# A change to a kernel

A Trainium2 kernel in raw Bass. Each change is traced through the code before it is run; then its result is given, and at the end why.

## The inputs

From the reference program:

~~~python
D_MODEL = 1024
BATCH = 1
SEQ = 1024
DEPTH = 1
DEC_BATCH = 8
DEC_SEQ = 4
PAST_LEN = 2048
PAGE_SIZE = 128
EXPAND = 2
D_MIX = EXPAND * D_MODEL
D_ATTN = D_MIX // 2
D_CONV = D_MIX - D_ATTN
HEAD_DIM = 64
N_HEADS = D_ATTN // HEAD_DIM
N_KV = 2
HPG = N_HEADS // N_KV
D_KV = N_KV * HEAD_DIM
BLK = 64
N_SEL = 16
WINDOW = 512
CMP_HID = 2 * HEAD_DIM
CONV_W = 3
N_BUCKETS = 32
MAX_DIST = 128
Q_BLOCK = 128
EPS = 1e-6
NEG = -1e30
PROJ_SIZES = (D_ATTN, D_KV, D_KV, D_KV, D_KV, D_KV, D_KV, 3 * N_HEADS, D_CONV, D_CONV, D_CONV, D_MIX)
D_IN = sum(PROJ_SIZES)
kernel_name = "hymba_nsa_shortconv_adaln_step"
_drawn_inputs = setup_inputs
def setup_inputs(seed: int = 0) -> dict:
    key = jax.random.key(seed)
    ks = jax.random.split(key, 32)
    n_pages = PAST_LEN // PAGE_SIZE
    n_used = DEC_BATCH * n_pages
    n_pool = n_used + n_used // 4
    win_buf = min(WINDOW, PAST_LEN)
    def nrm(k, shape, s=1.0):
        return s * jax.random.normal(k, shape, jnp.float32)
    page_table = jax.random.permutation(ks[0], n_pool)[:n_used].reshape(DEC_BATCH, n_pages).astype(jnp.int32)
    kv_page = (DEPTH, n_pool, PAGE_SIZE, N_KV, HEAD_DIM)
    kv_win = (DEPTH, DEC_BATCH, win_buf, N_KV, HEAD_DIM)
    return {
        "x_prompt": nrm(ks[1], (BATCH, SEQ, D_MODEL)),
        "x_sample": nrm(ks[2], (DEC_BATCH, DEC_SEQ, D_MODEL)),
        "cache_k_cmp": nrm(ks[3], kv_page),
        "cache_v_cmp": nrm(ks[4], kv_page),
        "cache_k_slc": nrm(ks[5], kv_page),
        "cache_v_slc": nrm(ks[6], kv_page),
        "cache_k_win": nrm(ks[7], kv_win),
        "cache_v_win": nrm(ks[8], kv_win),
        "state_conv": nrm(ks[9], (DEPTH, DEC_BATCH, CONV_W - 1, D_CONV)),
        "page_table": page_table,
        "c_prompt": nrm(ks[10], (BATCH, D_MODEL)),
        "c_sample": nrm(ks[11], (DEC_BATCH, D_MODEL)),
        "ada_w": nrm(ks[12], (DEPTH, D_MODEL, 3 * D_MODEL), 0.5 * D_MODEL ** -0.5),
        "ada_b": nrm(ks[13], (DEPTH, 3 * D_MODEL), 0.02),
        "norm_g": 1.0 + nrm(ks[14], (DEPTH, D_MODEL), 0.02),
        "w_in": nrm(ks[15], (DEPTH, D_MODEL, D_IN), D_MODEL ** -0.5),
        "cmp_pe_k": nrm(ks[16], (DEPTH, BLK, HEAD_DIM), 0.1),
        "cmp_w1_k": nrm(ks[17], (DEPTH, BLK * HEAD_DIM, CMP_HID), (BLK * HEAD_DIM) ** -0.5),
        "cmp_w2_k": nrm(ks[18], (DEPTH, CMP_HID, HEAD_DIM), CMP_HID ** -0.5),
        "cmp_pe_v": nrm(ks[19], (DEPTH, BLK, HEAD_DIM), 0.1),
        "cmp_w1_v": nrm(ks[20], (DEPTH, BLK * HEAD_DIM, CMP_HID), (BLK * HEAD_DIM) ** -0.5),
        "cmp_w2_v": nrm(ks[21], (DEPTH, CMP_HID, HEAD_DIM), CMP_HID ** -0.5),
        "conv_w": nrm(ks[22], (DEPTH, CONV_W, D_CONV), 0.5),
        "w_out": nrm(ks[23], (DEPTH, D_MIX, D_MODEL), D_MIX ** -0.5),
        "rel_bias": nrm(ks[24], (N_BUCKETS, N_HEADS), 0.5),
        "final_g": 1.0 + nrm(ks[25], (D_MODEL,), 0.02),
    }
def setup_inputs(seed=0):
    import zlib
    import numpy as np
    out = dict(_drawn_inputs(seed))
    spreads = {}
    factors = {'cache_k_cmp': 4.714,
     'cache_v_cmp': 3.38,
     'cache_k_slc': 7.066,
     'cache_v_slc': 6.008,
     'cmp_pe_k': 8.0,
     'cmp_pe_v': 8.0,
     'rel_bias': 3.376,
     'final_g': 2.803}
    for name, (base, spread) in spreads.items():
        noise = np.random.default_rng([zlib.crc32(name.encode()), seed]).standard_normal(out[name].shape)
        drawn = base * np.exp(spread * noise) if base else spread * noise
        out[name] = __import__('jax').numpy.asarray(drawn.astype(out[name].dtype))
    for name, factor in factors.items():
        out[name] = (out[name] * factor).astype(out[name].dtype)
    return out
~~~

## The kernel

This version passes the check below. Parts that the changes do not touch are left out, as marked.

~~~python
from contextlib import ExitStack
import concourse.bass as bass
from concourse import mybir
ALU = mybir.AluOpType
ACT = mybir.ActivationFunctionType
AX = mybir.AxisListType
F32 = mybir.dt.float32
F32R = mybir.dt.float32r
I32 = mybir.dt.int32
P = 128
D = 1024
S = 1024
NB, TS = 8, 4
# ... lines 14 to 16 left out
NTT = S // P + 1
CH = TOK // 3
PAST, PAGE, WIN, BLK = 2048, 128, 512, 64
NH, NG, HD = 16, 2, 64
HPG = NH // NG
DKV = NG * HD
NPT = 16
NPB = S // BLK
NSB = PAST // BLK
# ... lines 26 to 32 left out
C_KC, C_VC, C_KS, C_VS, C_KW, C_VW, C_G = (i * DKV for i in range(7))
CC, HC, BC, ZC, ZA, QQ = range(6)
# ... lines 35 to 41 stand in the diff
          final_g, k_ident, k_stack2, k_group, k_before, k_row, k_cmpd, k_edge, k_wedge, k_any,
          y_prompt, y_sample, p_kc, p_vc, p_ks, p_vs, p_kw, p_vw, p_cv,
# ... lines 44 to 47 left out
    def sb(name, shape, dt=F32, cx=None):
        return (cx or ctx).enter_context(nc.sbuf_tensor(name, shape, dt))
    def sem(name):
        return ctx.enter_context(nc.semaphore(name))
# ... lines 52 to 54 left out
        return bass.AP(ap.tensor, off, [list(x) for x in dims])
    def f32(ap):
        return ap.bitcast(F32)
    with ctx:
        PS = ctx.enter_context(nc.psum_tensor("PS", [P, 8, 512], F32))
# ... lines 60 to 65 left out
        ident = sb("ident", [P, P])
        gate = sb("gate", [9, D])
        qs = sb("qs", [P, 8, SAMP])
        vcol = sb("vcol", [P, 8, 29])
# ... lines 70 to 75 stand in the diff
        pgs = sb("pgs", [P, NB], I32)
        sg = sb("sg", [P, NTT, 3 * NH])
        kcs = sb("kcs", [P, NB * NSB])
        vcs = sb("vcs", [NSB, NB, DKV])
        kcp = sb("kcp", [P, NG, 2 * NPB], F32R)
        vcp = sb("vcp", [P, NG, P], F32R)
# ... lines 82 to 103 left out
        ssq = sb("ssq", [P, NTT], cx=c0)
        ms = sb("ms", [P, NTT], cx=c0)
        rms = sb("rms", [P, NTT], cx=c0)
# ... lines 107 to 129 left out
        tailr = sb("tailr", [18, D], cx=c2)
# ... lines 131 to 140 stand in the diff
        c4 = ExitStack()
        ksh, ksl, kwh, kwl = (sb(n, [P, NG, S], F32R, c4) for n in ("ksh", "ksl", "kwh", "kwl"))
        vsx, vwx = (sb(n, [P, 8, NG, P], F32R, c4) for n in ("vsx", "vwx"))
        near = sb("near", [P, NH, 2 * P], F32R, c4)
        edge = sb("edge", [P, P], cx=c4)
        edger = sb("edger", [P, P], F32R, c4)
# ... lines 147 to 155 stand in the diff
        rrec = sb("rrec", [P, 3, 8], cx=c4)
        rg = sb("rg", [P, 3, 8], cx=c4)
        qb = [sb(f"qb{i}", [P, 4, P], F32R, c4) for i in range(4)]
        pth = [sb(f"pth{i}", [P, 512], F32R, c4) for i in range(2)]
        ptl = [sb(f"ptl{i}", [P, 512], F32R, c4) for i in range(2)]
# ... lines 161 to 166 stand in the diff
        grp = sb("grp", [P, P], cx=c5)
        before = sb("before", [P, NSB, NSB], cx=c5)
# ... lines 169 to 209 left out
        yf = sb("yf", [P, D], cx=c6)
        yo = sb("yo", [P, D], cx=c6)
        s6 = sb("s6", [P, 4], cx=c6)
        c6.close()
        const_ld, c_ld, row_st, rel_ld = sem("const_ld"), sem("c_ld"), sem("row_st"), sem("rel_ld")
        adaw_ld = [sem(f"adaw_ld{i}") for i in range(2)]
# ... lines 216 to 222 stand in the diff
        w_hi, w_lo, p2_mm = sem("w_hi"), sem("w_lo"), sem("p2_mm")
        p2_ev = [sem(f"p2_ev{i}") for i in range(2)]
        q_hi, y_rdy, tail_rdy, tail_t, tail_ev = (sem(n) for n in
            ("q_hi", "y_rdy", "tail_rdy", "tail_t", "tail_ev"))
        ych_st, zab_st, q_st = sem("ych_st"), sem("zab_st"), sem("q_st")
        tb_mm, tb_ev, tb_rel = sem("tb_mm"), sem("tb_ev"), sem("tb_rel")
# ... lines 229 to 237 stand in the diff
        s_mm, m_rdy, mc_rdy, e_done, ec_done, r_rdy, n_act, n_dve, t_mm, pt_hi, pt_lo, pv_mm, o_ev, r_mm, r_ev = (sem(n) for n in
            ("s_mm", "m_rdy", "mc_rdy", "e_done", "ec_done", "r_rdy", "n_act", "n_dve", "t_mm", "pt_hi", "pt_lo", "pv_mm", "o_ev", "r_mm", "r_ev"))
        q_ld = [sem(f"q_ld{i}") for i in range(4)]
        za_ld = [sem(f"za_ld{i}") for i in range(2)]
        mix_st = [sem(f"mix_st{i}") for i in range(2)]
        c5_ld, g_st, gr_ld = sem("c5_ld"), sem("g_st"), sem("gr_ld")
        kg_ld = [sem(f"kg_ld{i}") for i in range(2)]
        vg_ld = [sem(f"vg_ld{i}") for i in range(4)]
        kw_ld = [sem(f"kw_ld{i}") for i in range(2)]
        vw_ld = [sem(f"vw_ld{i}") for i in range(4)]
        q5_rdy, nbn_rdy, t5, ev5, s5c_mm, m5c, e5c, pn_rdy, imp_mm, s5_mm, s5_ev, m5, e5, p5, b5_rd, o5_mm, o5_cp, ot_t, mix5_rdy, mix5_st, kn_t, kn_ev = (
            sem(n) for n in ("q5_rdy nbn_rdy t5 ev5 s5c_mm m5c e5c pn_rdy imp_mm s5_mm s5_ev m5 e5 p5 b5_rd o5_mm o5_cp ot_t mix5_rdy mix5_st kn_t kn_ev".split()))
# ... lines 250 to 257 stand in the diff
            return u // 16, u // 8 % 2, u % 8
# ... lines 259 to 264 left out
        ON_ACT = {0: ACT_A, 1: ACT_B}
        tile0 = [0]
        for w in range(NI):
# ... lines 268 to 274 stand in the diff
                self.eng, self.s, self.n = eng, s, 0
# ... lines 276 to 294 left out
        def _(sp):
# ... lines 296 to 307 left out
            sp.wait_ge(kv_mm, 2 * NTT)
# ... lines 309 to 322 left out
            sp.wait_ge(tail_ev, 8)
# ... lines 324 to 348 stand in the diff
            def load_q(u):
# ... lines 350 to 433 left out
        def _(po):
# ... lines 435 to 449 left out
            for tt in range(NTT):
                if tt >= 2:
                    po.wait_ge(x_t, tt - 1)
                src = xp[:, tt, :] if tt < NTT - 1 else xs
                po.dma_start(xb[tt % 2][0:rows_of(tt), :], src).then_inc(x_ld[tt % 2], 16)
            po.wait_ge(tb_ev, 1)
            rv = rows[:, :]
            po.dma_start(rowd, bass.AP(rv.tensor, rv.offset, [list(rv.ap[0]), [0, P], [1, XW]])).then_inc(row_st, 16)
            po.wait_ge(kv_ev, 2 * NTT)
            for which, (dst, col, t0) in enumerate(((p_kc, C_KC, 0), (p_vc, C_VC, 0), (p_ks, C_KS, 0), (p_vs, C_VS, 0),
                                 (p_kw, C_KW, 4), (p_vw, C_VW, 4))):
                po.dma_start(dst.rearrange("l b (t p) g d -> p (l b t) (g d)", p=P), kvt[:, t0:8, col:col + DKV]).then_inc(kc_st if which < 2 else out_st, 16)
                nout[0] += 0 if which < 2 else 16
            for dst, col in ((s_kc, C_KC), (s_vc, C_VC), (s_ks, C_KS), (s_vs, C_VS)):
                po.dma_start(dst.rearrange("l b t g d -> (l b t) (g d)"), kvs[0:SAMP, col:col + DKV]).then_inc(out_st, 16)
                nout[0] += 16
            for dst, buf, col in ((s_kw, cache_k_win, C_KW), (s_vw, cache_v_win, C_VW)):
                po.dma_start(dst[0, :, 0:WIN - TS, :, :].rearrange("b t g d -> b (t g d)"),
                             buf[0, :, TS:WIN, :, :].rearrange("b t g d -> b (t g d)")).then_inc(out_st, 16)
                for b in range(NB):
# ... lines 470 to 475 stand in the diff
                po.wait_ge(p2_ev[0], 3 * j + 3)
                po.dma_start(zad[j], zab[:, :]).then_inc(zab_st, 16)
                po.wait_ge(p2_ev[1], 3 * j + 3)
                for g in range(2):
                    half = slice(64 * g, 64 * g + 64)
                    po.dma_start(f32(qst[8 * g + j, 0:64, :]), f32(qhi[half, 0:S])).then_inc(q_st, 16)
                    po.dma_start(f32(qst[8 * g + j, 64:128, :]), f32(qlo[half, 0:S])).then_inc(q_st, 16)
            po.wait_ge(tail_ev, 8)
            po.dma_start(p_cv.rearrange("l b r c -> (l b r) c"), tailr[0:2, :]).then_inc(tail_st, 16)
            po.dma_start(s_cv.rearrange("l b r c -> (l b r) c"), tailr[2:18, :]).then_inc(tail_st, 16)
# ... lines 486 to 489 left out
            po.wait_ge(row_st, 16)
# ... lines 491 to 507 stand in the diff
            po.wait_ge(sg_rdy, 2)
# ... lines 509 to 512 left out
            po.wait_ge(pv_mm, tile0[NI])
# ... lines 514 to 516 left out
            for b in range(NB):
# ... lines 518 to 521 left out
                po.indirect_dma_start(flat2(kb[b % 2]), None, ksrc, bass.IndirectOffsetOnAxis(idxs[:, b:b + 1], 0)).then_inc(kg_ld[b % 2], 16)
# ... lines 523 to 536 left out
        def _(pe):
# ... lines 538 to 609 left out
            def tails(j):
# ... lines 611 to 613 left out
                pe.transpose(PS[0:18, 6, 0:P], tail[:, :], ident[:, :]).then_inc(tail_t, 1)
# ... lines 615 to 620 left out
                pe.wait_ge(p2_ev[e], 24)
# ... lines 622 to 645 stand in the diff
                for m in range(32):
                    if m < 31:
# ... lines 648 to 668 stand in the diff
                for half in range(2):
                    for q in range(4):
                        ins = pe.transpose(PS[:, 2 * a + half, q * P:(q + 1) * P], kvt[:, 4 * half + q, col:col + DKV], ident[:, :])
                    ins.then_inc(kt_t, 1)
            pe.wait_ge(kt_hi, 4)
# ... lines 674 to 681 stand in the diff
                if h == 0:
                    pe.wait_ge(q_ld[u % 4], 16 * (u // 4 + 1))
                if n >= 2:
                    pe.wait_ge(e_done, n - 1)
                b0 = 2 * (n % 2)
                q = qb[u % 4][:, h, :]
                kh, kl = (ksh, ksl) if w % 2 == 0 else (kwh, kwl)
                k, parts = keys_of(w)
                a = (i + 1) * P - k
                for c, m in enumerate(parts):
                    last, masked = c == len(parts) - 1, w % 2 and i >= 4 and c == 0
                    pe.matmul(PS[:, b0 + c, 0:m], q, kh[:, g, a:a + m], start=True, stop=False)
                    ins = pe.matmul(PS[:, b0 + c, 0:m], q, kl[:, g, a:a + m], start=False, stop=not (last or masked))
                    if masked:
                        ins = pe.matmul(PS[:, b0 + c, 0:P], identr[:, :], edger[:, :], start=False, stop=not last)
                    if last:
                        r = min(2 * P, k)
                        head = HPG * g + 4 * hs + h
                        pe.matmul(PS[:, b0 + c, m - r:m], identr[:, :], near[:, head, 2 * P - r:2 * P], start=False, stop=False)
                        ins = pe.matmul(PS[:, b0 + c, m - r:m], identr[:, :], nearl[:, head, 2 * P - r:2 * P], start=False, stop=True)
                    a += m
                if w % 2 and h == 3:
                    for hh in range(4):
                        c0_ = 384 + 2 * NPB * hh
                        ins = pe.matmul(PS[:, b0 + 1, c0_:c0_ + 2 * NPB], qb[u % 4][:, hh, :], kcp[:, g, :], start=True, stop=True)
                ins.then_inc(s_mm, 1)
            def turn_p(w, t):
# ... lines 709 to 716 left out
                for h in range(4):
                    cmp_ = w % 2 and t == tiles_of(w) - 1
                    src = prc[w % 3][:, h, :] if cmp_ else pr[w % 3][:, h, t * P:(t + 1) * P]
# ... lines 720 to 740 left out
            for w in range(2):
                for h in range(4):
                    scores(w, h)
            behind = None
# ... lines 745 to 754 stand in the diff
                            behind = (w, t)
# ... lines 756 to 760 left out
            pe.wait_ge(pt_lo, tile0[NI])
# ... lines 762 to 868 left out
        def _(act):
            def hi(tt):
                n = rows_of(tt)
                act.wait_ge(h_ev, tt + 1)
                act.activation(hhi[:, :, tt * P:tt * P + n], h32[:, :, 0:n], ACT.Copy).then_inc(h_hi, 1)
            def kv_evac(tt, c):
                m, n = 2 * tt + c, rows_of(tt)
                act.wait_ge(kv_mm, m + 1)
                cols = slice(c * KV0, c * KV0 + (KV0, KV1)[c])
                act.activation(kvt[:, tt, cols] if tt < NTT - 1 else kvs[0:n, cols], PS[0:n, KVB[m % 4], 0:(KV0, KV1)[c]], ACT.Copy).then_inc(kv_ev, 1)
            for tt in range(NTT):
                n = rows_of(tt)
                act.wait_ge(x_ld[tt % 2], 16 * (tt // 2 + 1))
                if tt:
# ... lines 883 to 891 stand in the diff
                    act.wait_ge(ada_ev, 6)
                    act.wait_ge(wk_ld, 32)
                    for c in range(2):
                        act.activation(wkh[c][:, :, :], wkr[c][:, :, :], ACT.Copy).then_inc(wk_hi, 1)
# ... lines 896 to 901 left out
            act.wait_ge(kv_mm, 2 * NTT)
            act.wait_ge(h_lo, NTT)
            def split(j, kind, first):
                n = NK * j + kind
                act.wait_ge(wr_ld[kind % 2], wr_count(j, kind))
                if not first:
                    act.wait_ge(p2_mm, n - 1)
                act.activation(wh[kind % 2][:, :, :], wr[kind % 2][:, :, :], ACT.Copy).then_inc(w_hi, 1)
            def ev(j, kind):
                n = NK * j + kind
                src = PS[:, 3 * (kind % 2):3 * (kind % 2) + 3, 0:CH]
# ... lines 913 to 939 left out
            for c in range(2):
                for m in range(32):
                    act.wait_ge(x3_t, 64 * c + 2 * m + 2)
                    if 32 * c + m >= 2:
                        act.wait_ge(x3_mm, 32 * c + m - 1)
                    bank = (2 * m + 1) % 4
                    for g in range(NG):
                        ins = act.activation(xt[m % 2][64:128, g, :], PS[64 * g:64 * g + 64, bank, 0:CB], ACT.Copy)
                    ins.then_inc(xe[1], 1)
# ... lines 949 to 966 stand in the diff
                    for g in range(NG):
                        for r in range(2):
                            ins = act.activation(kh[64 * r:64 * r + 64, g, 512 * half:512 * half + 512], PS[64 * g:64 * g + 64, 2 * a + half, :], ACT.Copy)
                    ins.then_inc(kt_hi, 1)
            for v, col in ((vsx, C_VS), (vwx, C_VW)):
                act.activation(v[:, :, :, 0:64], kvt[:, 0:8, col:col + DKV].rearrange("p t (g d) -> p t g d", g=NG), ACT.Copy).then_inc(vb_hi, 1)
            act.wait_ge(c4_ld, 64)
            act.activation(identr[:, :], ident[:, :], ACT.Copy).then_inc(vb_hi, 1)
            act.activation(edger[:, :], edge[:, :], ACT.Copy).then_inc(vb_hi, 1)
            act.activation(near[:, :, :], nearr, ACT.Copy).then_inc(vb_hi, 1)
            def exps(w, h):
                n, u = 4 * w + h, w // 2
                g, hs, i = unit(u)
                act.wait_ge(m_rdy, n + 1)
                if h == 0 and w >= 3:
                    act.wait_ge(t_mm, tile0[w - 2])
                k, parts = keys_of(w)
                b0, r = 2 * (n % 2), w % 3
                out = pr[r][:, h, 0:k].rearrange("p (a b) -> p a b", a=len(parts))
                act.activation(out, PS[:, b0:b0 + len(parts), 0:parts[0]], ACT.Exp, bias=nm[:, r, h:h + 1], accum_out=rsum[:, r, h:h + 1]).then_inc(e_done, 1)
                if w % 2 and h == 3:
                    act.wait_ge(mc_rdy, u + 1)
                    act.activation(prc[r][:, :, 0:2 * i + 2], cs[:, :, 0:2 * i + 2], ACT.Exp).then_inc(ec_done, 1)
# ... lines 990 to 995 left out
            def high(w, t):
# ... lines 997 to 1000 left out
                act.activation(pth[tc % 2][:, :], PS[:, 4 + tc % 2, :], ACT.Copy).then_inc(pt_hi, 1)
            def sums(u):
# ... lines 1003 to 1005 left out
                act.activation(osb[:, :], PS[:, 6, :], ACT.Copy).then_inc(o_ev, 1)
            for w in range(2):
                for h in range(4):
                    exps(w, h)
            scale(0)
            behind, ahead = None, None
# ... lines 1012 to 1026 stand in the diff
                    behind = w // 2
            sums(NU - 1)
            act.wait_ge(r_mm, NU)
            act.wait_ge(kn_t, 1)
            act.activation(knt[:, :, :], PS[:, 5, 256:256 + 2 * SAMP].rearrange("p (a c) -> p a c", a=2), ACT.Copy).then_inc(kn_ev, 1)
            gi = [0]
            def copy_group(dst, k=P, m=4):
                n = gi[0]
                act.wait_ge(t5, n + 1)
                act.activation(dst, PS[0:k, 6 + n % 2, 0:m * P].rearrange("p (a c) -> p a c", a=m), ACT.Copy).then_inc(ev5, 1)
# ... lines 1037 to 1071 left out
            def wo_high(j):
                act.wait_ge(wo_ld[j % 2], 16 * (2 * (j // 2 + 1) if j < 8 else 8 + (j - 8) // 2 + 1))
                act.activation(woh[:, j, :], wor[j % 2][:, :], ACT.Copy).then_inc(wo_hi, 1)
            def mix_high(tt):
                n = rows_of(tt)
                act.wait_ge(mr_ld[tt % 2], 16 * (tt // 2 + 1))
                if tt:
                    act.wait_ge(y_mm, tt)
                act.activation(mh[:, :, 0:n], mr[tt % 2][:, :, 0:n], ACT.Copy).then_inc(m_hi, 1)
            def squares(tt):
                n = rows_of(tt)
# ... lines 1083 to 1091 stand in the diff
            for tt in range(NTT):
                if tt + 1 < NTT:
# ... lines 1094 to 1096 left out
        def _(dve):
# ... lines 1098 to 1100 left out
            dve.wait_ge(idx_ld, 16 * (2 + NB))
            dve.wait_ge(idx_a, 1)
# ... lines 1103 to 1108 stand in the diff
            dve.wait_ge(ct_dve, 1)
            dve.tensor_tensor(relx[0:32, :], relx[0:32, :], rel31[:, :], ALU.subtract).then_inc(tb_rel, 1)
            for ch in range(6):
                dve.wait_ge(ada_mm, ch + 1)
                out = adar[:, 512 * ch:512 * ch + 512] if ch < 4 else gate[:, 512 * (ch - 4):512 * (ch - 3)]
                dve.tensor_tensor(out, PS[0:9, 1 + ch % 2, :], adab[:, 512 * ch:512 * ch + 512], ALU.add).then_inc(ada_ev, 1)
# ... lines 1115 to 1117 left out
            dve.scalar_tensor_tensor(scA[:, :, :], both[:, 8:16, :], 1.0, ext(vcol[:, :, 9], (0, 9)), ALU.add, ALU.mult).then_inc(ada_col, 1)
# ... lines 1119 to 1121 left out
            dve.tensor_copy(tcmp[:, :, :], PS[:, 7, XW:XW + 64].rearrange("p (m h) -> p m h", m=4)).then_inc(tb_ev, 1)
# ... lines 1123 to 1131 stand in the diff
                    for c in range(2):
                        dve.wait_ge(wk_hi, c + 1)
                        dve.tensor_tensor(wkl[c][:, :, :], wkr[c][:, :, :], f32(wkh[c][:, :, :]), ALU.subtract).then_inc(wk_lo, 1)
                dve.wait_ge(x_t, tt + 1)
                bank = 3 + 2 * (tt % 2)
                for k in range(KC):
                    src = PS[:, bank + k // 4, P * (k % 4):P * (k % 4) + n]
# ... lines 1139 to 1156 left out
            def split(j, kind, first):
                n = NK * j + kind
                dve.wait_ge(w_hi, n + 1)
                if not first:
                    dve.wait_ge(p2_mm, n - 1)
                dve.tensor_tensor(wl[kind % 2][:, :, :], wr[kind % 2][:, :, :], f32(wh[kind % 2][:, :, :]), ALU.subtract).then_inc(w_lo, 1)
            def ev(j, kind):
                n = NK * j + kind
                src = PS[:, 3 * (kind % 2):3 * (kind % 2) + 3, 0:CH]
# ... lines 1166 to 1208 left out
            for c in range(2):
                for m in range(32):
                    dve.wait_ge(x3_t, 64 * c + 2 * m + 1)
                    if 32 * c + m >= 2:
                        dve.wait_ge(x3_mm, 32 * c + m - 1)
                    bank = (2 * m) % 4
                    for g in range(NG):
                        ins = dve.tensor_copy(xt[m % 2][0:64, g, :], PS[64 * g:64 * g + 64, bank, 0:CB])
                    ins.then_inc(xe[0], 1)
# ... lines 1218 to 1234 stand in the diff
                    cols = slice(512 * half, 512 * half + 512)
                    for g in range(NG):
# ... lines 1237 to 1240 left out
            for n, (v, col) in enumerate(((vsx, C_VS), (vwx, C_VW))):
                dve.wait_ge(vb_hi, n + 1)
                dve.tensor_tensor(v[:, :, :, 64:128], kvt[:, 0:8, col:col + DKV].rearrange("p t (g d) -> p t g d", g=NG), f32(v[:, :, :, 0:64]), ALU.subtract).then_inc(vb_lo, 1)
# ... lines 1244 to 1248 left out
            dve.tensor_tensor(nearl[:, :, :], nearr, f32(near[:, :, :]), ALU.subtract).then_inc(vb_lo, 1)
# ... lines 1250 to 1323 left out
            for w in range(NI):
                for h, part in enumerate(slots(w)):
                    for t in part or [None]:
# ... lines 1327 to 1330 left out
                        if t in (None, part.start) and w + 2 < NI:
                            maxima(w + 2, h)
# ... lines 1333 to 1339 stand in the diff
            low(*behind)
            gate_o(NU - 1)
            dve.wait_ge(pv_mm, tile0[NI])
# ... lines 1343 to 1431 left out
            def mix_low(tt):
                n = rows_of(tt)
                dve.wait_ge(m_hi, tt + 1)
                dve.tensor_tensor(ml[:, :, 0:n], mr[tt % 2][:, :, 0:n], f32(mh[:, :, 0:n]), ALU.subtract).then_inc(m_lo, 1)
            mix_low(0)
            for j in range(16):
                dve.wait_ge(wo_hi, j + 1)
                dve.tensor_tensor(wol[:, j, :], wor[j % 2][:, :], f32(woh[:, j, :]), ALU.subtract).then_inc(wo_lo, 1)
            dve.wait_ge(c6_ld, 32)
            for tt in range(NTT):
                n, b0 = rows_of(tt), 2 * (tt % 4)
                if tt + 1 < NTT:
# ... lines 1444 to 1450 stand in the diff
                    dve.wait_ge(c6_ld, 48)
                dve.tensor_tensor(yf[0:n, :], out, gbc[0:n, :], ALU.mult).then_inc(y_ev, 1)
# ... lines 1453 to 1461 stand in the diff
        'cache_k_win', 'cache_v_win', 'state_conv', 'page_table', 'c_prompt', 'c_sample', 'ada_w',
        'ada_b', 'norm_g', 'w_in', 'cmp_pe_k', 'cmp_w1_k', 'cmp_w2_k', 'cmp_pe_v', 'cmp_w1_v',
        'cmp_w2_v', 'conv_w', 'w_out', 'rel_bias', 'final_g']
# ... lines 1465 to 1512 left out
~~~

## The check

Each version is built for the chip and then run in the instruction-level simulator with its race detector on. The run must end, and the outputs must be finite and agree with the reference within bounds. A version can fail by a data race, a semaphore race, a deadlock, NaN or inf, wrong values, a read of memory that it has not written, or a refusal by the build. The simulator fills memory that was never written with NaN and refuses most reads of bytes that still belong to an earlier tile.

## Change 1, to the kernel above

~~~diff
--- before.py
+++ after.py
@@ -35,7 +35,7 @@
 NK = 6
 XR, XW = 255, 384
 CB = 2 * P + NPB + 1
-ACT_A, ACT_B = {0}, {0}
+ACT_A, ACT_B = {0, 1}, {0, 1}
 def build(nc: "bass.Bass", x_prompt, x_sample, cache_k_cmp, cache_v_cmp, cache_k_slc, cache_v_slc, cache_k_win,
           cache_v_win, state_conv, page_table, c_prompt, c_sample, ada_w, ada_b, norm_g, w_in,
           cmp_pe_k, cmp_w1_k, cmp_w2_k, cmp_pe_v, cmp_w1_v, cmp_w2_v, conv_w, w_out, rel_bias,
@@ -70,6 +70,7 @@
         tcmp = sb("tcmp", [P, 4, NH])
         sc = sb("sc", [P, 4])
         idxc = sb("idxc", [P, 2], I32)
+        idxq = sb("idxq", [P, 2, 4], I32)
         idxs = sb("idxs", [P, NB], I32)
         pidx = sb("pidx", [P, 2], I32)
         pgc = sb("pgc", [P, 2], I32)
@@ -131,10 +132,11 @@
         c2.close()
         cA.close()
         c3 = ExitStack()
-        xbl = [sb(f"xbl{i}", [P, BLK * DKV], cx=c3) for i in range(2)]
-        xpl = sb("xpl", [NPB + 1, BLK * DKV], cx=c3)
-        w1 = sb("w1", [P, 32, P], cx=c3)
-        w2 = sb("w2", [P, P], cx=c3)
+        QT = BLK // 4 * DKV
+        xq = [None] + [sb(f"xq{i}", [P, 2, QT], cx=c3) for i in (1, 2, 3)]
+        xpq = [sb(f"xpq{i}", [NPB + 1, QT], cx=c3) for i in range(4)]
+        w1 = [sb(f"w1{i}", [P, 32, P], cx=c3) for i in range(2)]
+        w2 = [sb(f"w2{i}", [P, P], cx=c3) for i in range(2)]
         xt = [sb(f"xt{i}", [P, NG, CB], cx=c3) for i in range(2)]
         hs3 = sb("hs3", [P, NG, CB], cx=c3)
         c3.close()
@@ -147,9 +149,8 @@
         identr = sb("identr", [P, P], F32R, c4)
         stack2 = sb("stack2", [P, 64], cx=c4)
         anyc = sb("anyc", [P, 1], cx=c4)
-        pr = [sb(f"pr{i}", [P, 4, S], cx=c4) for i in range(3)]
+        pr = [sb(f"pr{i}", [P, 4, S], cx=c4) for i in range(2)]
         prc = [sb(f"prc{i}", [P, 4, P], cx=c4) for i in range(3)]
-        nearr = pr[2][:, :, :].rearrange("p a (b c) -> p (a b) c", c=2 * P)
         cs = sb("cs", [P, 4, NPB], cx=c4)
         nm = sb("nm", [P, 3, 8], cx=c4)
         rsum = sb("rsum", [P, 3, 8], cx=c4)
@@ -161,6 +162,9 @@
         osb = sb("osb", [P, 512], cx=c4)
         zau = [sb(f"zau{i}", [P, 4, P], cx=c4) for i in range(2)]
         mixs = [sb(f"mixs{i}", [P, 4, P], cx=c4) for i in range(2)]
+        pr.append(sb("pr2", [P, 4, S], cx=c4))
+        nearr = pr[2][:, :, :].rearrange("p a (b c) -> p (a b) c", c=2 * P)
+        xq[0] = pr[2][:, :, :].rearrange("p (a b) c -> p a (b c)", a=2)
         c4.close()
         c5 = ExitStack()
         NSEL, NWIN = PAST // P, WIN // P
@@ -216,7 +220,7 @@
         ct_pe, ct_dve, ada_mm, ada_ev, ada_t, ada_col = (sem(n) for n in
             ("ct_pe", "ct_dve", "ada_mm", "ada_ev", "ada_t", "ada_col"))
         x_ld = [sem(f"x_ld{i}") for i in range(2)]
-        x_ms, x_rms, x_sq, x_n, x_t, h_ev, h_hi, h_lo = (sem(n) for n in ("x_ms", "x_rms", "x_sq", "x_n", "x_t", "h_ev", "h_hi", "h_lo"))
+        x_ms, x_act, x_n, x_t, h_ev, h_hi, h_lo = (sem(n) for n in ("x_ms", "x_act", "x_n", "x_t", "h_ev", "h_hi", "h_lo"))
         wk_ld, wk_hi, wk_lo, kv_mm, kv_ev = (sem(n) for n in ("wk_ld", "wk_hi", "wk_lo", "kv_mm", "kv_ev"))
         dch, pch = sem("dch"), sem("pch")
         wr_ld = [sem(f"wr_ld{i}") for i in range(2)]
@@ -229,9 +233,10 @@
         out_st, tail_st = sem("out_st"), sem("tail_st")
         nout = [0]
         idx_ld, idx_a, idx_b, kc_st = sem("idx_ld"), sem("idx_a"), sem("idx_b"), sem("kc_st")
-        xbl_ld = [sem(f"xbl_ld{i}") for i in range(2)]
-        xpl_ld, w12_ld, x3_t, x3_mm, pe_rdy, hs_rdy, k3_mm, v3_mm, k3_hi, k3_ev, v3_ev, v3_hi = (sem(n) for n in
-            ("xpl_ld", "w12_ld", "x3_t", "x3_mm", "pe_rdy", "hs_rdy", "k3_mm", "v3_mm", "k3_hi", "k3_ev", "v3_ev", "v3_hi"))
+        xq_ld = [sem(f"xq_ld{i}") for i in range(4)]
+        xp_ld = [sem(f"xp_ld{i}") for i in range(4)]
+        w2_ld, x3_t, x3_mm, pe_rdy, hs_rdy, c3_mm, c3_hi, c3_ev = (sem(n) for n in
+            ("w2_ld", "x3_t", "x3_mm", "pe_rdy", "hs_rdy", "c3_mm", "c3_hi", "c3_ev"))
         xe = [sem(f"xe{i}") for i in range(2)]
         c4_ld, kt_t, kt_hi, kt_lo, vb_hi, vb_lo, sg_rdy, pad0 = (sem(n) for n in
             ("c4_ld", "kt_t", "kt_hi", "kt_lo", "vb_hi", "vb_lo", "sg_rdy", "pad0"))
@@ -250,8 +255,8 @@
         wo_ld = [sem(f"wo_ld{i}") for i in range(2)]
         mr_ld = [sem(f"mr_ld{i}") for i in range(2)]
         xf_ld = [sem(f"xf_ld{i}") for i in range(2)]
-        c6_ld, wo_hi, wo_lo, m_hi, m_lo, y_mm, y_ev, y_sum, y_sq, y_ms, y_rms, y_out, y_st = (
-            sem(n) for n in "c6_ld wo_hi wo_lo m_hi m_lo y_mm y_ev y_sum y_sq y_ms y_rms y_out y_st".split())
+        c6_ld, wo_hi, wo_lo, m_hi, m_lo, y_mm, y_ev, y_sum, y_act, y_ms, y_out, y_st = (
+            sem(n) for n in "c6_ld wo_hi wo_lo m_hi m_lo y_mm y_ev y_sum y_act y_ms y_out y_st".split())
         NU = 32
         NI = 2 * NU
         def unit(u):
@@ -268,7 +273,7 @@
             tile0.append(tile0[-1] + tiles_of(w))
         def slots(w):
             n = tiles_of(w)
-            cuts = [(n * q + 3) // 4 for q in range(5)]
+            cuts = [(n * q + 2) // 4 for q in range(5)]
             return [range(cuts[q], cuts[q + 1]) for q in range(4)]
         class Chain:
             def __init__(self, eng, s):
@@ -324,25 +329,23 @@
             sp.wait_ge(ych_st, 16 * 8)
             sp.wait_ge(zab_st, 16 * 8)
             sp.wait_ge(q_st, 16 * 32)
+            sp.wait_ge(kc_st, 32)
+            sp.wait_ge(tail_st, 32)
             for c, (pe_, w1_, w2_, rows_) in enumerate(((cmp_pe_k, cmp_w1_k, cmp_w2_k, p_kc), (cmp_pe_v, cmp_w1_v, cmp_w2_v, p_vc))):
-                if c == 0:
-                    sp.wait_ge(kc_st, 32)
-                    sp.wait_ge(tail_st, 32)
-                else:
-                    sp.wait_ge(x3_t, 64)
-                sp.dma_start(xpl[0:NPB, :], rows_.rearrange("l b (n t) g d -> (l b n) (t g d)", t=BLK)).then_inc(xpl_ld, 16)
-                for g in range(NG):
-                    sp.dma_start(xpl[NPB:NPB + 1, :].rearrange("p (t c) -> p t c", c=DKV)[:, :, 64 * g:64 * g + 64], pe_).then_inc(xpl_ld, 16)
-                if c:
-                    sp.wait_ge(x3_mm, 32)
-                sp.dma_start(w1[:, :, :], w1_.rearrange("l (t p) c -> p (l t) c", p=P)).then_inc(w12_ld, 16)
-                if c:
-                    sp.wait_ge(k3_mm, 1)
+                for q in range(4):
+                    n, toks = 4 * c + q, slice(16 * q, 16 * q + 16)
+                    sp.dma_start(w1[c][:, 8 * q:8 * q + 8, :], w1_.rearrange("l (t p) c -> p (l t) c", p=P)[:, 8 * q:8 * q + 8, :]).then_inc(xp_ld[q], 16)
+                    if n >= 4:
+                        sp.wait_ge(x3_t, 16 * (n - 3))
+                    sp.dma_start(xpq[q][0:NPB, :], rows_.rearrange("l b (n t) g d -> (l b n) t (g d)", t=BLK)[:, toks, :]).then_inc(xp_ld[q], 16)
+                    for g in range(NG):
+                        sp.dma_start(xpq[q][NPB:NPB + 1, :].rearrange("p (t c) -> p t c", c=DKV)[:, :, 64 * g:64 * g + 64], pe_[:, toks, :]).then_inc(xp_ld[q], 16)
                 for a in range(2):
-                    sp.dma_start(w2[:, 64 * a:64 * a + 64], w2_.rearrange("l p c -> (l p) c")).then_inc(w12_ld, 16)
-            sp.wait_ge(v3_mm, 1)
+                    sp.dma_start(w2[c][:, 64 * a:64 * a + 64], w2_.rearrange("l p c -> (l p) c")).then_inc(w2_ld, 16)
             sp.wait_ge(row_st, 16)
+            sp.wait_ge(x3_t, 80)
             sp.dma_start(nearr, flat(rowd, P - 1, [(XW - 1, P), (P * XW, NH), (1, 2 * P)])).then_inc(c4_ld, 16)
+            sp.wait_ge(c3_mm, 2)
             sp.dma_start(edge[:, :], k_edge).then_inc(c4_ld, 16)
             sp.dma_start(stack2[:, :], k_stack2).then_inc(c4_ld, 16)
             sp.dma_start(anyc[:, :], k_any).then_inc(c4_ld, 16)
@@ -470,6 +473,15 @@
                     po.dma_start(dst[0, b, WIN - TS:WIN, :, :].rearrange("t g d -> t (g d)"),
                                  kvs[TS * b:TS * b + TS, col:col + DKV]).then_inc(out_st, 16)
                 nout[0] += 16 * 9
+            def gather_quarter(c, q):
+                cache = (cache_k_cmp, cache_v_cmp)[c]
+                src = cache.rearrange("l n (e t) g d -> (l n e) (t g d)", e=8)
+                for T in range(2):
+                    po.indirect_dma_start(xq[q][:, T, :], None, src, bass.IndirectOffsetOnAxis(idxq[:, T, q:q + 1], 0)).then_inc(xq_ld[q], 16)
+            po.wait_ge(idx_b, 3)
+            po.wait_ge(kv_mm, 2 * NTT)
+            po.wait_ge(h_lo, NTT)
+            gather_quarter(0, 0)
             for j in range(8):
                 po.wait_ge(y_rdy, j + 1)
                 po.dma_start(mixd[8 + j], ych[:, :]).then_inc(ych_st, 16)
@@ -491,17 +503,16 @@
             po.wait_ge(tail_st, 32)
             for e in (0, 1):
                 po.wait_ge(p2_ev[e], 24)
-            po.wait_ge(idx_b, 2)
-            for c, cache in enumerate((cache_k_cmp, cache_v_cmp)):
-                src = cache.rearrange("l n (h t) g d -> (l n h) (t g d)", h=2)
-                for T in range(2):
-                    if c:
-                        po.wait_ge(x3_t, 64)
-                    po.indirect_dma_start(xbl[T][:, :], None, src, bass.IndirectOffsetOnAxis(idxc[:, T:T + 1], 0)).then_inc(xbl_ld[T], 16)
-            po.wait_ge(xbl_ld[0], 32)
-            po.wait_ge(xbl_ld[1], 32)
+            for c in range(2):
+                for q in range(4):
+                    if 4 * c + q >= 4:
+                        po.wait_ge(x3_t, 16 * (4 * c + q - 3))
+                    if 4 * c + q:
+                        gather_quarter(c, q)
+            for q in range(4):
+                po.wait_ge(xq_ld[q], 2 * 32)
             po.memset(f32(vcp[:, :, :]), 0.0).then_inc(pad0, 1)
-            po.wait_ge(v3_mm, 1)
+            po.wait_ge(c3_mm, 2)
             for r in range(3):
                 ins = po.memset(prc[r][:, :, :], 0.0)
             ins.then_inc(pad0, 1)
@@ -622,24 +633,22 @@
             pe.wait_ge(tail_ev, 8)
             for c in range(2):
                 def turn(t):
-                    if t == 0:
-                        pe.wait_ge(xbl_ld[0], 16 * (c + 1))
-                        pe.wait_ge(xbl_ld[1], 16 * (c + 1))
-                        pe.wait_ge(xpl_ld, 48 * (c + 1))
+                    q = t // 16
+                    if t % 16 == 0:
+                        pe.wait_ge(xq_ld[q], 32 * (c + 1))
+                        pe.wait_ge(xp_ld[q], 64 * (c + 1))
                     n = 64 * c + t
                     if n >= 4:
                         pe.wait_ge(xe[t % 2], n // 2 - 1)
-                    col = slice(t * DKV, (t + 1) * DKV)
-                    pe.transpose(PS[:, t % 4, 0:P], xbl[0][:, col], ident[:, :])
-                    pe.transpose(PS[:, t % 4, P:2 * P], xbl[1][:, col], ident[:, :])
-                    pe.transpose(PS[:, t % 4, 2 * P:CB], xpl[:, col], ident[0:NPB + 1, 0:NPB + 1]).then_inc(x3_t, 1)
+                    col = slice(t % 16 * DKV, (t % 16 + 1) * DKV)
+                    pe.transpose(PS[:, t % 4, 0:P], xq[q][:, 0, col], ident[:, :])
+                    pe.transpose(PS[:, t % 4, P:2 * P], xq[q][:, 1, col], ident[:, :])
+                    pe.transpose(PS[:, t % 4, 2 * P:CB], xpq[q][:, col], ident[0:NPB + 1, 0:NPB + 1]).then_inc(x3_t, 1)
                 def pair(m):
-                    if m == 0:
-                        pe.wait_ge(w12_ld, 48 * (c + 1))
                     for e in (0, 1):
                         pe.wait_ge(xe[e], 32 * c + m + 1)
                     for g in range(NG):
-                        ins = pe.matmul(PS[:, 4 + g, 0:CB], w1[:, m, :], xt[m % 2][:, g, :], start=(m == 0), stop=(m == 31))
+                        ins = pe.matmul(PS[:, 4 + g, 0:CB], w1[c][:, m, :], xt[m % 2][:, g, :], start=(m == 0), stop=(m == 31))
                     ins.then_inc(x3_mm, 1)
                 turn(0)
                 turn(1)
@@ -648,21 +657,22 @@
                         turn(2 * m + 2)
                         turn(2 * m + 3)
                     pair(m)
+                pe.wait_ge(w2_ld, 32 * (c + 1))
                 pe.wait_ge(hs_rdy, c + 1)
                 if c == 0:
                     for g in range(NG):
-                        pe.matmul(PS[64 * g:64 * g + 64, 6, 0:2 * P], w2[:, 0:64], hs3[:, g, 0:2 * P], start=True, stop=True)
+                        pe.matmul(PS[64 * g:64 * g + 64, 6, 0:2 * P], w2[c][:, 0:64], hs3[:, g, 0:2 * P], start=True, stop=True)
                     for g in range(NG):
-                        ins = pe.matmul(PS[:, 7, NPB * g:NPB * g + NPB], w2[:, :], hs3[:, g, 2 * P:2 * P + NPB], start=True, stop=True)
-                    ins.then_inc(k3_mm, 1)
+                        ins = pe.matmul(PS[:, 7, NPB * g:NPB * g + NPB], w2[c][:, :], hs3[:, g, 2 * P:2 * P + NPB], start=True, stop=True)
+                    ins.then_inc(c3_mm, 1)
                 else:
-                    pe.wait_ge(k3_ev, 2)
+                    pe.wait_ge(c3_ev, 2)
                     for b in range(NB):
                         for g in range(NG):
-                            pe.matmul(PS[0:NSB, 6 + b // 4, (b % 4) * P + 64 * g:(b % 4) * P + 64 * g + 64], hs3[:, g, NSB * b:NSB * b + NSB], w2[:, 0:64], start=True, stop=True)
+                            pe.matmul(PS[0:NSB, 6 + b // 4, (b % 4) * P + 64 * g:(b % 4) * P + 64 * g + 64], hs3[:, g, NSB * b:NSB * b + NSB], w2[c][:, 0:64], start=True, stop=True)
                     for g in range(NG):
-                        ins = pe.matmul(PS[0:NPB, 4, 64 * g:64 * g + 64], hs3[:, g, 2 * P:2 * P + NPB], w2[:, 0:64], start=True, stop=True)
-                    ins.then_inc(v3_mm, 1)
+                        ins = pe.matmul(PS[0:NPB, 4, 64 * g:64 * g + 64], hs3[:, g, 2 * P:2 * P + NPB], w2[c][:, 0:64], start=True, stop=True)
+                    ins.then_inc(c3_mm, 1)
             pe.wait_ge(xe[0], 64)
             pe.wait_ge(xe[1], 64)
             for a, col in enumerate((C_KS, C_KW)):
@@ -674,8 +684,7 @@
             pe.wait_ge(kt_lo, 4)
             pe.wait_ge(vb_hi, 2)
             pe.wait_ge(vb_lo, 2)
-            pe.wait_ge(v3_ev, 3)
-            pe.wait_ge(k3_ev, 2)
+            pe.wait_ge(c3_ev, 5)
             def scores(w, h):
                 u, n = w // 2, 4 * w + h
                 g, hs, i = unit(u)
@@ -745,10 +754,10 @@
             for w in range(NI):
                 for h, part in enumerate(slots(w)):
                     for t in part or [None]:
+                        if t in (None, part.start) and w + 2 < NI:
+                            scores(w + 2, h)
                         if t is not None:
                             turn_p(w, t)
-                        if t in (None, part.start) and w + 2 < NI:
-                            scores(w + 2, h)
                         if t is not None:
                             if behind:
                                 values(*behind)
@@ -883,9 +892,9 @@
                     act.wait_ge(h_lo, tt)
                     act.wait_ge(h_hi, tt)
                 act.activation(h32[0:n, :, :].rearrange("p a b -> p (a b)"), xb[tt % 2][0:n, :], ACT.Square,
-                               accum_out=ssq[0:n, tt:tt + 1]).then_inc(x_sq, 1)
+                               accum_out=ssq[0:n, tt:tt + 1]).then_inc(x_act, 1)
                 act.wait_ge(x_ms, tt + 1)
-                act.activation(rms[0:n, tt:tt + 1], ms[0:n, tt:tt + 1], ACT.Sqrt).then_inc(x_rms, 1)
+                act.activation(rms[0:n, tt:tt + 1], ms[0:n, tt:tt + 1], ACT.Sqrt).then_inc(x_act, 1)
                 if tt == 0:
                     act.wait_ge(ada_t, 1)
                     act.wait_ge(ada_mm, 6)
@@ -949,18 +958,18 @@
                 act.wait_ge(pe_rdy, c + 1)
                 act.wait_ge(x3_mm, 32 * (c + 1))
                 if c:
-                    act.wait_ge(k3_mm, 1)
+                    act.wait_ge(c3_mm, 1)
                 for g in range(NG):
                     ins = act.activation(hs3[:, g, :], PS[:, 4 + g, 0:CB], ACT.Silu, bias=pebias[:, c:c + 1])
                 ins.then_inc(hs_rdy, 1)
                 if c == 0:
-                    act.wait_ge(k3_mm, 1)
-                    act.activation(kcp[:, :, 0:NPB], PS[:, 7, 0:2 * NPB].rearrange("p (g n) -> p g n", g=NG), ACT.Copy).then_inc(k3_hi, 1)
+                    act.wait_ge(c3_mm, 1)
+                    act.activation(kcp[:, :, 0:NPB], PS[:, 7, 0:2 * NPB].rearrange("p (g n) -> p g n", g=NG), ACT.Copy).then_inc(c3_hi, 1)
                 else:
-                    act.wait_ge(v3_mm, 1)
+                    act.wait_ge(c3_mm, 2)
                     act.wait_ge(pad0, 1)
-                    act.activation(vcp[0:NPB, :, 0:64], PS[0:NPB, 4, 0:P].rearrange("p (g d) -> p g d", g=NG), ACT.Copy).then_inc(v3_hi, 1)
-            act.wait_ge(v3_mm, 1)
+                    act.activation(vcp[0:NPB, :, 0:64], PS[0:NPB, 4, 0:P].rearrange("p (g d) -> p g d", g=NG), ACT.Copy).then_inc(c3_hi, 1)
+            act.wait_ge(c3_mm, 2)
             for a, kh in enumerate((ksh, kwh)):
                 for half in range(2):
                     act.wait_ge(kt_t, 2 * a + half + 1)
@@ -1012,15 +1021,15 @@
             for w in range(NI):
                 for h, part in enumerate(slots(w)):
                     for t in part or [None]:
+                        if t in (None, part.start):
+                            if ahead:
+                                exps(*ahead)
+                            ahead = (w + 2, h) if w + 2 < NI else None
                         if t is not None:
                             high(w, t)
                             if behind is not None:
                                 sums(behind)
                                 behind = None
-                        if t in (None, part.start):
-                            if ahead:
-                                exps(*ahead)
-                            ahead = (w + 2, h) if w + 2 < NI else None
                     if w + 1 < NI and h == 2:
                         scale(w + 1)
                 if w % 2:
@@ -1083,9 +1092,9 @@
                 act.wait_ge(y_sum, tt + 1)
                 if tt:
                     act.wait_ge(y_st, 16 * tt)
-                act.activation(yo[0:n, :], yf[0:n, :], ACT.Square, accum_out=s6[0:n, 0:1]).then_inc(y_sq, 1)
+                act.activation(yo[0:n, :], yf[0:n, :], ACT.Square, accum_out=s6[0:n, 0:1]).then_inc(y_act, 1)
                 act.wait_ge(y_ms, tt + 1)
-                act.activation(s6[0:n, 2:3], s6[0:n, 1:2], ACT.Sqrt).then_inc(y_rms, 1)
+                act.activation(s6[0:n, 2:3], s6[0:n, 1:2], ACT.Sqrt).then_inc(y_act, 1)
             mix_high(0)
             for j in range(16):
                 wo_high(j)
@@ -1103,6 +1112,10 @@
             link(dve.tensor_scalar(pidx[:, 1:2], pidx[:, 0:1], 7, None, ALU.bitwise_and))
             link(dve.tensor_scalar(pidx[:, 0:1], pidx[:, 0:1], 1, None, ALU.bitwise_and))
             dve.scalar_tensor_tensor(idxc[:, :], pgc[:, :], 2, ext(bass.AP(pidx[:, 0:1].tensor, pidx[:, 0:1].offset, [list(pidx[:, 0:1].ap[0])]), (0, 2)), ALU.mult, ALU.add).then_inc(idx_b, 1)
+            dve.wait_ge(idx_b, 1)
+            for q in range(4):
+                ins = dve.tensor_scalar(idxq[:, :, q], idxc[:, :], 4, q, ALU.mult, ALU.add)
+            ins.then_inc(idx_b, 1)
             dve.scalar_tensor_tensor(idxs[:, :], pgs[:, :], 8, ext(bass.AP(pidx[:, 1:2].tensor, pidx[:, 1:2].offset, [list(pidx[:, 1:2].ap[0])]), (0, NB)), ALU.mult, ALU.add).then_inc(idx_b, 1)
             dve.wait_ge(ct_pe, 1)
             dve.tensor_copy(vcol[:, :, :], PS[:, 7, 0:232].rearrange("p (k c) -> p k c", c=29)).then_inc(ct_dve, 1)
@@ -1123,9 +1136,9 @@
             for tt in range(NTT):
                 n = rows_of(tt)
                 one = slice(tt, tt + 1)
-                dve.wait_ge(x_sq, tt + 1)
+                dve.wait_ge(x_act, 2 * tt + 1)
                 dve.tensor_scalar(ms[0:n, one], ssq[0:n, one], 1.0 / D, EPS, ALU.mult, ALU.add).then_inc(x_ms, 1)
-                dve.wait_ge(x_rms, tt + 1)
+                dve.wait_ge(x_act, 2 * tt + 2)
                 link(dve.reciprocal(rstd[0:n, one], rms[0:n, one]))
                 dve.tensor_scalar(xb[tt % 2][0:n, :], xb[tt % 2][0:n, :], rstd[0:n, one], None, ALU.mult).then_inc(x_n, 1)
                 if tt == 0:
@@ -1218,17 +1231,17 @@
                 dve.wait_ge(x3_mm, 32 * (c + 1))
                 dve.tensor_copy(pebias[:, c:c + 1], PS[:, 4, CB - 1:CB]).then_inc(pe_rdy, 1)
                 if c == 0:
-                    dve.wait_ge(k3_mm, 1)
-                    dve.wait_ge(k3_hi, 1)
-                    dve.tensor_copy(kcs[:, :], PS[:, 6, 0:2 * P]).then_inc(k3_ev, 1)
-                    dve.tensor_tensor(kcp[:, :, NPB:2 * NPB], PS[:, 7, 0:2 * NPB].rearrange("p (g n) -> p g n", g=NG), f32(kcp[:, :, 0:NPB]), ALU.subtract).then_inc(k3_ev, 1)
+                    dve.wait_ge(c3_mm, 1)
+                    dve.wait_ge(c3_hi, 1)
+                    dve.tensor_copy(kcs[:, :], PS[:, 6, 0:2 * P]).then_inc(c3_ev, 1)
+                    dve.tensor_tensor(kcp[:, :, NPB:2 * NPB], PS[:, 7, 0:2 * NPB].rearrange("p (g n) -> p g n", g=NG), f32(kcp[:, :, 0:NPB]), ALU.subtract).then_inc(c3_ev, 1)
                 else:
-                    dve.wait_ge(v3_mm, 1)
-                    dve.wait_ge(v3_hi, 1)
+                    dve.wait_ge(c3_mm, 2)
+                    dve.wait_ge(c3_hi, 2)
                     for q in range(2):
-                        dve.tensor_copy(vcs[:, 4 * q:4 * q + 4, :], PS[0:NSB, 6 + q, :].rearrange("p (b c) -> p b c", c=DKV)).then_inc(v3_ev, 1)
-                    dve.tensor_tensor(vcp[0:NPB, :, 64:128], PS[0:NPB, 4, 0:P].rearrange("p (g d) -> p g d", g=NG), f32(vcp[0:NPB, :, 0:64]), ALU.subtract).then_inc(v3_ev, 1)
-            dve.wait_ge(v3_mm, 1)
+                        dve.tensor_copy(vcs[:, 4 * q:4 * q + 4, :], PS[0:NSB, 6 + q, :].rearrange("p (b c) -> p b c", c=DKV)).then_inc(c3_ev, 1)
+                    dve.tensor_tensor(vcp[0:NPB, :, 64:128], PS[0:NPB, 4, 0:P].rearrange("p (g d) -> p g d", g=NG), f32(vcp[0:NPB, :, 0:64]), ALU.subtract).then_inc(c3_ev, 1)
+            dve.wait_ge(c3_mm, 2)
             for a, (kh, kl) in enumerate(((ksh, ksl), (kwh, kwl))):
                 for half in range(2):
                     dve.wait_ge(kt_hi, 2 * a + half + 1)
@@ -1333,7 +1346,7 @@
                     if w + 1 < NI:
                         if h == 1:
                             factors(w + 1)
-                        for hh in ((), (0, 1), (2,), (3,))[h]:
+                        for hh in ((), (0, 1), (2, 3), ())[h]:
                             scale(w + 1, hh)
                     if h == 3 and w % 2 == 0 and w:
                         gate_o(w // 2 - 1)
@@ -1444,7 +1457,7 @@
                     mix_low(tt + 1)
                 dve.wait_ge(y_mm, tt + 1)
                 if tt:
-                    dve.wait_ge(y_sq, tt)
+                    dve.wait_ge(y_act, 2 * tt)
                     dve.wait_ge(y_out, tt)
                 out = PS[0:n, b0:b0 + 2, :].rearrange("p a b -> p (a b)")
                 if tt == NTT - 1:
@@ -1453,9 +1466,9 @@
                 dve.wait_ge(y_ev, tt + 1)
                 dve.wait_ge(xf_ld[tt % 2], 16 * (tt // 2 + 1))
                 dve.tensor_tensor(yf[0:n, :], yf[0:n, :], xf[tt % 2][0:n, :], ALU.add).then_inc(y_sum, 1)
-                dve.wait_ge(y_sq, tt + 1)
+                dve.wait_ge(y_act, 2 * tt + 1)
                 dve.tensor_scalar(s6[0:n, 1:2], s6[0:n, 0:1], 1.0 / D, EPS, ALU.mult, ALU.add).then_inc(y_ms, 1)
-                dve.wait_ge(y_rms, tt + 1)
+                dve.wait_ge(y_act, 2 * tt + 2)
                 link(dve.reciprocal(s6[0:n, 3:4], s6[0:n, 2:3]))
                 dve.scalar_tensor_tensor(yo[0:n, :], yf[0:n, :], s6[0:n, 3:4], fgb[0:n, :], ALU.mult, ALU.mult).then_inc(y_out, 1)
 _INS = ['x_prompt', 'x_sample', 'cache_k_cmp', 'cache_v_cmp', 'cache_k_slc', 'cache_v_slc',
~~~

### Trace

1. The diff, in order.
 - `ACT_A, ACT_B` grow to `{0, 1}`.
 - New `idxq [P,2,4]` I32.
 - c3 gets `xq[1..3]`, four `xpq`, two `w1` and two `w2`. `xq[0]` becomes a view of `pr2`, which moves to the end of c4.
 - `x_sq`/`x_rms` merge into `x_act`, and `y_sq`/`y_rms` into `y_act`.
 - `xbl_ld`, `xpl_ld`, `w12_ld` become `xq_ld[4]`, `xp_ld[4]`, `w2_ld`. The k3/v3 semaphores merge into `c3_mm`, `c3_hi`, `c3_ev`.
 - `slots` rounds with +2.
 - SP loads by quarters; the pool queue gathers by quarters, the first one early.
 - PE reads the quarters, and `scores` precedes `turn_p`.
 - ACT runs `exps` before `high`; DVE builds `idxq` and moves `scale` of head 3.

2. ACT/DVE counters. ACT increments `x_act` twice a tile, square then root. DVE waits for `2*tt+1`, then `2*tt+2`: 1,2 at tt=0, 9,10 at tt=4 and 17,18 at tt=8. `y_act` is the same, and `dve.wait_ge(y_act, 2 * tt)` covers both operations of the previous tile. Each has a single incrementing engine, so these close.

3. Gather indices. `idxc` is page*2+h, at most 319. `idxq = 4*idxc+q` gives page*8+4h+q, at most 1279, exact in the fp32 datapath. The source view with `e=8` has rows of 16 tokens * 128 = 2048 elements, equal to `QT`. `idx_b` becomes 1 (`idxc`), 2 (`idxq`), 3 (`idxs`); DVE waits for 1 before reading `idxc`, and the pool queue waits for 3. Values and order hold.

4. Layout. c3 is 49152 + 32768 + 32768 + 1024 + 4368 + 2184 = 122264 bytes. The printed c4 buffers ahead of `pr2` are 32768 + 16384 + 16384 + 1536 + 260 + 32768 + 6144 + 256 + 384 + 8192 + 8192 + 2048 + 8192 = 133508 bytes. From a common base, `pr2` starts above c3, so `xq[0]` does not cover `xq[1]` or `w1`. The early gather also has to miss the phase-2 buffers; those declarations are left out, so that overlap cannot be decided. c4's total is unchanged.

5. Could a gather overwrite a quarter still being read? For n=4+q the pool queue waits for `x3_t >= 16*(q+1)`: 16 at n=4, 64 at n=7. PE reads quarter q in turns 16q to 16q+15, whose last transpose brings `x3_t` to that value. `xq_ld[q]` then holds two increments of 16 for c=0, and PE consumed 32 before those turns. The second pair comes strictly after the wait, so memory and semaphore are both ordered. The `nearr` load waits for `x3_t >= 80`, past turn 79, the last reader of `xq[0]`.

6. `xp_ld[q]` by hand. Each (c,q) issues one `w1` DMA, one `xpq` rows DMA and two `pe_` DMAs, 64 in all. PE waits with `pe.wait_ge(xp_ld[q], 64 * (c + 1))`, so the totals agree.

7. Is 64 reached only by the four DMAs of c=0? SP's order at n=4 is first `sp.dma_start(w1[c][:, 8*q:8*q+8, :], ...).then_inc(xp_ld[q], 16)` and only afterwards `if n >= 4: sp.wait_ge(x3_t, 16 * (n - 3))`. After n=3, SP issues the two `w2[0]` loads and then the `w1[1]` load of quarter 0, with no wait between. That fifth DMA increments `xp_ld[0]` while PE may still be at turn 0 waiting for 64. Three of the first four DMAs plus this one also make 64, for example with `pe_` for g=1 outstanding.

8. Does the shared SP queue order the completions? The Trainium skill's DMA page says completion is not FIFO per issuing engine, that each engine posts its own +1, and that two in-flight DMAs sharing a semaphore can satisfy a wait before the first has landed. Nothing in the code restores the order: the next wait, `x3_t >= 16`, stands behind the `w1[1]` issue. PE's wait for 64 can therefore be met by different sets of increments, and the transpose of `xpq[0]` or the matmul with `w1[0]` can run on bytes not landed.

9. The other quarters. At n=5, SP has passed `x3_t >= 16` and issues `w1[1]` quarter 1 on `xp_ld[1]`. PE tests `xp_ld[1] >= 64` at turn 16, just after that same sixteenth increment, so nothing puts the test before the issue. At n=6 the gate is 32 against the test of turn 32, and at n=7 it is 48 against turn 48. All four quarters share the fault.

10. `w2_ld`. The c=0 loads give 32. The c=1 loads follow `x3_t >= 64`. PE reaches 64 at turn 63, but has `pair(30)`, `pair(31)` and then `pe.wait_ge(w2_ld, 32)` still ahead. The later increments can arrive before that test with a c=0 load notionally unfinished, a second instance of the fault. The replaced code held back its `w1` reload with `x3_mm >= 32` and its `w2` reload with `k3_mm >= 1`; those waits left with the removed block.

11. c3 counters. `c3_mm` goes 1 (K), 2 (V), `c3_hi` 1, 2, and `c3_ev` 2 then 5, each from one engine. PE's `c3_ev >= 2` covers both K evacuations before it writes banks 6 and 7 again, and `c3_ev >= 5` covers all. These are sound.

12. Slot order. For one tile the cuts are 0,0,1,1,1, so the tile falls in slot 1; for eight they are 0,2,4,6,8. `scores(w+2,h)` waits for the exponentials of (w+2,h-2), which ACT issues at the start of slot h-1, before its `high`. That depends on maxima from DVE slot h-2. At a window boundary, `exps(w+2,3)` runs at the start of slot (w+1,0). No cycle appears in the printed lines. Head 3's `scale(w+1)` at DVE slot 2 needs `exps(w+1,3)`, issued in ACT slot (w,0). The bodies of `turn_p` and `scale` are left out.

13. Weighing. The unguarded `w1[1]` increment on `xp_ld[0]` exists on every schedule as an ordering gap, and it is met early in the compression phase, at turn 0. It should be reported as a semaphore race. The unlanded-data reads follow from the same gap, and an overlap of the early gather is only possible, since the deciding declarations are left out. The forecast is a failure on the wait that different increments can meet.

Verdict before the run: it fails with a semaphore race (chance of passing: 10 in 100).

### Result

The version failed with a semaphore race.

~~~text
SemaphoreRace: SP (I-209) increments semaphore 156:xp_ld0 from 64 to 80 and is not ordered after PE (I-5198)'s wait for it >= 64, which can be met by SP (I-191) (incremented it to 16), SP (I-192) (incremented it to 32), SP (I-193) (incremented it to 48), SP (I-194) (incremented it to 64) and also by SP (I-192) (incremented it to 32), SP (I-193) (incremented it to 48), SP (I-194) (incremented it to 64) and this update: on hardware the wait may pass after either.
~~~

## Trying a fix

Step 7 found this: I-209 is SP's `w1[1]` load, taking `xp_ld0` from 64 to 80; I-191 to I-194 are its c=0 loads. Step 9 covers quarters 1 to 3, step 10 `w2_ld`. Every c=1 increment must follow PE's wait or the increments it counted.

~~~diff
--- before.py
+++ after.py
@@ -335,10 +335,12 @@
                 for q in range(4):
                     n, toks = 4 * c + q, slice(16 * q, 16 * q + 16)
-                    sp.dma_start(w1[c][:, 8 * q:8 * q + 8, :], w1_.rearrange("l (t p) c -> p (l t) c", p=P)[:, 8 * q:8 * q + 8, :]).then_inc(xp_ld[q], 16)
                     if n >= 4:
                         sp.wait_ge(x3_t, 16 * (n - 3))
+                    sp.dma_start(w1[c][:, 8 * q:8 * q + 8, :], w1_.rearrange("l (t p) c -> p (l t) c", p=P)[:, 8 * q:8 * q + 8, :]).then_inc(xp_ld[q], 16)
                     sp.dma_start(xpq[q][0:NPB, :], rows_.rearrange("l b (n t) g d -> (l b n) t (g d)", t=BLK)[:, toks, :]).then_inc(xp_ld[q], 16)
                     for g in range(NG):
                         sp.dma_start(xpq[q][NPB:NPB + 1, :].rearrange("p (t c) -> p t c", c=DKV)[:, :, 64 * g:64 * g + 64], pe_[:, toks, :]).then_inc(xp_ld[q], 16)
+                if c:
+                    sp.wait_ge(w2_ld, 32)
                 for a in range(2):
                     sp.dma_start(w2[c][:, 64 * a:64 * a + 64], w2_.rearrange("l p c -> (l p) c")).then_inc(w2_ld, 16)
~~~

The gate at `16 * (q + 1)` follows turn 16q, where PE tests `xp_ld[q]`, so no c=1 load can help meet that test. The `w2[1]` loads follow both increments counted to 32. Neither wait depends on a later SP load, so no cycle arises; counts and space stay unchanged. The remaining risk is a fault that the race hid, chiefly the early gather over left-out phase-2 buffers, or the moved c4 buffers against later ones. Chance of passing: 76 in 100.

The patched version passed the check.

The pass confirms both edits together. `xp_ld` is cured: each c=1 increment follows PE's test for 64. The `w2_ld` hunk closes the gap of step 10, which no message reported, so its need is not proven by a run. The patch gives up the early issue of `w1[1]`, each quarter now one gate later; a wait for `xp_ld[q] >= 64` before that load would also order it. The patched version was not run on a chip.

## Why change 1 failed

The deciding rule, from the DMA page of the Trainium skill, is that DMAs in flight on one semaphore can fill each other's count. Among such DMAs, an increment that a wait does not count is safe only behind that wait or behind the increments it counted. Before the change the single `w1` could be reloaded only after `x3_mm >= 32`, which also stood behind PE's `w12_ld` test. A chip could be harmed too: PE may read `w1[0]` or `xpq[0]` before the data lands.

The trace in hindsight. The forecast was right. Steps 7 and 8 decided it, and both hold. Step 7's example leaves a `pe_` load outstanding where the message leaves the `w1[0]` load; both sum to 64. The message confirms only quarter 0. Step 9's other quarters and step 10's `w2_ld` follow from the code but were not reported; the patched version closes both, the latter by making SP wait for `w2_ld >= 32` before the `w2[1]` loads. Its pass, with the early gather and the new slot order kept, settles for the simulator the overlap left open in step 4 and the cycle left open in step 12, both resting on left-out lines.

To carry over. When a DMA load into a fresh buffer is moved ahead of a reuse wait but keeps a shared semaphore, check that the consumer's earlier-count wait, or the increments it counts, is ordered before that issue; a free buffer does not make the semaphore free.
